# A change to a kernel

A Trainium2 kernel in raw Bass. Each change is traced through the code before it is run; then its result is given, and at the end why.

## The inputs

From the reference program:

~~~python
D_MODEL = 1024
BATCH = 1
SEQ = 512
DEPTH = 2
DEC_BATCH = 8
DEC_SEQ = 1
PAST_LEN = 1024
PAGE_SIZE = 128
N_MIXERS = 2
N_SWA_LAYERS = (DEPTH + 1) // 2
N_SSM_LAYERS = DEPTH // 2
HEAD_DIM = 64
N_HEADS = D_MODEL // HEAD_DIM
N_KV_HEADS = 4
GQA_GROUP = N_HEADS // N_KV_HEADS
WINDOW = 128
ATTN_BLOCK = WINDOW
CACHE_WIN = min(WINDOW, PAST_LEN)
PROMPT_WIN = min(WINDOW, SEQ)
SSM_GROUP = 16
N_SSM_GROUPS = D_MODEL // SSM_GROUP
SSM_STATE = 64
D_FF = 2816
CONV_W = 3
RMS_EPS = 1e-6
DT_MIN = 1e-3
DT_MAX = 1e-1
kernel_name = "swa_sink_s5_convffn_hybrid_step"
F32 = jnp.float32
~~~

The reference program's inputs, by name, type and shape:

~~~text
x_prompt: float32 [1, 512, 1024]
x_sample: float32 [8, 1, 1024]
cache_k: float32 [1, 8, 128, 4, 64]
cache_v: float32 [1, 8, 128, 4, 64]
state_ssm_re: float32 [1, 8, 64, 64]
state_ssm_im: float32 [1, 8, 64, 64]
state_conv: float32 [2, 8, 2, 5632]
norm_mix: float32 [2, 1024]
norm_ffn: float32 [2, 1024]
w_qkv: float32 [1, 1024, 1536]
w_o: float32 [1, 1024, 1024]
q_norm: float32 [1, 64]
k_norm: float32 [1, 64]
sinks: float32 [1, 16]
ssm_a_re: float32 [1, 64, 64]
ssm_a_im: float32 [1, 64, 64]
ssm_log_dt: float32 [1, 64]
ssm_b_re: float32 [1, 64, 64, 16]
ssm_b_im: float32 [1, 64, 64, 16]
ssm_c_re: float32 [1, 64, 16, 64]
ssm_c_im: float32 [1, 64, 16, 64]
ssm_d: float32 [1, 1024]
w_glu: float32 [1, 1024, 2048]
w_up: float32 [2, 1024, 5632]
conv_w: float32 [2, 3, 5632]
conv_b: float32 [2, 5632]
w_down: float32 [2, 2816, 1024]
~~~

## The kernel

This version passes the check below. Parts that the changes do not touch are left out, as marked.

~~~python
import math
from contextlib import ExitStack
import concourse.bass as bass
from concourse import mybir
ALU = mybir.AluOpType
ACT = mybir.ActivationFunctionType
AX = mybir.AxisListType
F32 = mybir.dt.float32
F32R = mybir.dt.float32r
BF16 = mybir.dt.bfloat16
P = 128
D, SEQ, NS = 1024, 512, 8
TOK = SEQ + NS
HALF = TOK // 2
KT = D // P
FF, F2 = 2816, 5632
NPAIR = FF // P // 2
# ... lines 18 to 21 left out
CH = 8
NC = SEQ // CH
GP = GROUPS // 2
JQ = 4
NJ = GP // JQ
# ... lines 27 to 32 stand in the diff
for _l in range(2):
    if _l:
        STAGES.append(("glu", "wglu", 0, 16, KT))
    for _h in range(2):
        STAGES.append((f"up{_l}{_h}", "wup", (_l * 2 + _h) * 2 * NPAIR, 2 * NPAIR, KT))
        STAGES.append((f"dn{_l}{_h}", "wdn", (_l * 2 + _h) * KT, KT, NPAIR))
BASE, _u = {}, 0
for _s in STAGES:
    BASE[_s[0]] = _u
    _u += _s[3]
ORDER = [s[0] for s in STAGES]
INFO = {s[0]: s for s in STAGES}
NORM_OF = {"qkv": 0, "up00": 1, "up10": 3}
PREPARES = {"wo": 1, "dn01": 2, "glu": 3}
# ... lines 47 to 52 left out
def trunk_program(nc, i, o):
    with ExitStack() as ctx:
        sems = {}
        def sem(name):
            if name not in sems:
                sems[name] = ctx.enter_context(nc.semaphore(name))
            return sems[name]
        cur = [(nc.sbuf_base + 63) // 64 * 64]
        def place(name, cols, dt=F32, at=None):
            size = (cols * (2 if dt == BF16 else 4) + 31) // 32 * 32
            off = cur[0] if at is None else at
            if at is None:
                cur[0] += size
            t = nc.alloc_sbuf_tensor_at(name, [P, cols], dt, offset=off)
            return t, off
        x, _ = place("x", KT * TOK)
        w_raw, w_hi, w_lo = [], [], []
        for b in range(2):
            w_raw.append(place(f"w_raw{b}", NPAIR * P)[0])
            w_hi.append(place(f"w_hi{b}", NPAIR * P, F32R)[0])
# ... lines 73 to 80 stand in the diff
        XW = NC + NS + 1
        UW = NC + 2 * NS
        YW = NC + NS
        cur[0] += 4 * (GROUPS * UW + 2 * GP * XW)
        qkvT, _ = place("qkvT", 12 * TOK, at=D1)
        vtok, _ = place("vtok", NB * 256, at=D1 + 48 * TOK)
        vc, _ = place("vc", NS * 256, at=D1 + 48 * TOK + 4096)
        kc, _ = place("kc", NS * 256, at=D0 + 8 * KT * TOK)
        new_rows, _ = place("new_rows", 512, at=D0 + 8 * KT * TOK + 8192)
        probs = [place(f"probs{b}", NB * 256, at=HX + 4096 * b)[0] for b in range(2)]
        probsT = [place(f"probsT{b}", 7 * P, at=HX + 8192 + 3584 * b)[0] for b in range(2)]
        ksT, _ = place("ksT", NS * 2 * P, at=HX + 15360)
        s_st, _ = place("s_st", P, at=HX + 23552)
        s_pr, _ = place("s_pr", P, at=HX + 24064)
        s_pT, _ = place("s_pT", P, at=HX + 24576)
        qk_rms, _ = place("qk_rms", TOK, at=HX + 25088)
        up_row = [place(f"up_row{b}", UCOL, at=D1 + 2112 * b)[0] for b in range(2)]
# ... lines 98 to 103 stand in the diff
        wst, _ = place("wst", GP * 2 * P, at=HX)
        yc = [place(f"yc{b}", CH * P, at=HX + 4 * CH * P * b)[0] for b in range(2)]
        u_in, _ = place("u_in", GROUPS * UW, at=D1)
        xst, _ = place("xst", GP * 2 * XW, at=D1 + 4 * GROUPS * UW)
        hg, _ = place("hg", KT * TOK, at=D1 + 4 * GROUPS * UW)
        z_hi, _ = place("z_hi", KT * TOK, F32R, at=D1)
        z_lo, _ = place("z_lo", KT * TOK, F32R, at=D1 + 4 * GROUPS * UW)
        glu_in = [place(f"glu_in{b}", TOK, at=D0 + 2112 * b)[0] for b in range(2)]
        glu_out, _ = place("glu_out", TOK, at=D0 + 4224)
        ones, _ = place("ones", P)
        head_mean, _ = place("head_mean", 2 * 2 * QK - 2)
        ident, _ = place("ident", P)
        ident16, _ = place("ident16", P, BF16)
        masks, _ = place("masks", 1024, BF16)
        gains, _ = place("gains", 4 * KT)
        qk_gain, _ = place("qk_gain", 2)
        dskip, _ = place("dskip", GROUPS)
        step_sel, _ = place("step_sel", CH)
        rstd_u, _ = place("rstd_u", UW)
        sink, _ = place("sink", HEADS)
        nsink, _ = place("nsink", HEADS)
        sink_row, _ = place("sink_row", 1)
        nsink_row, _ = place("nsink_row", 1)
        eps, _ = place("eps", 1)
        soft, _ = place("soft", 2 * 16)
        s_soft, _ = place("s_soft", 8)
        sq = [place(f"sq{b}", TOK)[0] for b in range(2)]
        sqs, _ = place("sqs", TOK)
        rstd, _ = place("rstd", TOK)
        cw, _ = place("cw", 44 * 3)
        cb, _ = place("cb", 44)
        cbuf, _ = place("cbuf", 2 * 44 * NS)
        pre, _ = place("pre", 44 * NS)
        crow, _ = place("crow", 44 * 10)
        h0, _ = place("h0", 2 * GP * NS)
        ah0, _ = place("ah0", 2 * GP * NS)
        x_fin, _ = place("x_fin", 2 * GP)
        mag8, _ = place("mag8", GP)
        rec, REC = place("rec", JQ * 2 * P)
        ptmp, _ = place("ptmp", 2 * JQ * 64)
        bb, BB = place("bb", 2 * GP * GC)
        cc, CC = place("cc", 2 * GP * GC)
        NL = 9
        pw, _ = place("pw", NL * 2 * 2 * GP)
        ccd, _ = place("ccd", 4 * JQ * 2 * 2 * GC, at=BB)
        rsb = [sq[1], sqs]
        skip_d, _ = place("skip_d", GROUPS * GC, at=REC)
        vrot = [place(f"vrot{b}", JQ * NC, at=REC + 1024 * b)[0] for b in range(2)]
        vtmp = [place(f"vtmp{b}", JQ * NC, at=REC + 2048 + 1024 * b)[0] for b in range(2)]
        zst = [place(f"zst{b}", 2 * JQ * NC, at=CC + 2048 * b)[0] for b in range(2)]
        head_rows, _ = place("head_rows", QK * P, at=D0 + 16384)
        prm, _ = place("prm", 16 * GP, at=D0 + 8192)
        braw, _ = place("braw", 2 * GP * GC, at=D0)
        btmp, _ = place("btmp", 2 * GP * GC, at=D0 + 4096)
        assert cur[0] <= nc.sbuf_usable_end, (cur[0], nc.sbuf_usable_end)
        ps = ctx.enter_context(nc.psum_tensor("ps", [P, 8, 512], F32))
        def scratch(name, shape):
            return nc.dram_tensor(name, shape, F32).ap()
        g_scr = scratch("g_scr", (NJ, P, JQ * 2 * P))
        c_scr = scratch("c_scr", (NJ, P, JQ * 2 * P))
        e_scr = scratch("e_scr", (NJ, P, 2 * JQ * NC))
        h_scr = scratch("h_scr", (D, TOK))
        def tiles(t, k, n=1, w=TOK):
            return t[:, bass.ds(k * w, n * w)]
        def halves(ap):
            return ap.rearrange("p (h n) -> p h n", h=2)
# ... lines 170 to 175 stand in the diff
        sq_done, sqs_done = sem("sq_done"), sem("sqs_done")
        hx_hi_done, hx_ready = sem("hx_hi_done"), sem("hx_ready")
        stat_done, sd_done, rstd_done = sem("stat_done"), sem("sd_done"), sem("rstd_done")
        op_ready, hid_ready = sem("op_ready"), sem("hid_ready")
# ... lines 180 to 182 left out
        silu_done, hid_prod, hid_hi_done = sem("silu_done"), sem("hid_prod"), sem("hid_hi_done")
# ... lines 184 to 186 left out
        def loop(eng, n, first, body):
            for k in range(first):
                body(k)
            with eng.Fori(first, n) as k:
# ... lines 191 to 194 left out
        def by_step(ap):
            return ap.rearrange("p (c s) -> p s c", s=CH)
# ... lines 197 to 199 left out
        def _(sp):
            def load_unit(stage, n):
                name, w, row, _, kt = INFO[stage]
                for b in range(2):
                    u = BASE[stage] + 2 * n + b
                    sp.wait_ge(lo_done, u + 1)
                    src = i[w][bass.ds(row + 2 * n + b, 1)].rearrange("o p c -> (o p) c")
                    sp.dma_start(w_raw[b][:, 0:kt * P], src).then_inc(w_in[b], 16)
            def load_stage(stage, first=0):
                with sp.Fori(first, INFO[stage][3] // 2) as n:
                    load_unit(stage, n)
# ... lines 211 to 256 left out
            store(o["k_prompt"], tiles(qkvT, 8, 2).rearrange("p (k t) -> p k t", k=2)[:, :, SEQ - P:SEQ])
            store(o["v_prompt"], tiles(qkvT, 10, 2).rearrange("p (k t) -> p k t", k=2)[:, :, SEQ - P:SEQ])
# ... lines 259 to 263 left out
            def conv_out(layer):
                sp.wait_ge(crow_done, 44 * (layer + 1))
                store(o["conv_rows"][layer], crow[:])
                store(o["conv_second"][layer], cbuf[:, 44 * NS:2 * 44 * NS])
            sp.wait_ge(sem("scr_out"), 16 * 3 * NJ)
# ... lines 269 to 280 left out
            sp.wait_ge(units_done, BASE["dn01"] + 2)
            for j in range(NJ):
                sp.dma_start(wst[:, j * 1024:(j + 1) * 1024], g_scr[j]).then_inc(sem("g_in"), 16)
            sp.wait_ge(sem("u_zeroed"), 1)
            for k in range(KT):
                if k % 2 == 0:
                    load_unit(*(("dn01", 2 + k // 2) if k < 4 else ("glu", k // 2 - 2)))
                sp.wait_ge(sem("h_done"), k + 1)
                sp.dma_start(h_scr[k * P:(k + 1) * P, :], tiles(hg, k)).then_inc(sem(f"h_out{k % 2}"), 16)
                if k >= 1:
                    u_tile(k - 1)
            def load_step(j):
# ... lines 293 to 297 left out
                sp.dma_start(recs[j % 2][:], c_scr[j]).then_inc(sem(f"c_in{j % 2}"), 16)
            u_tile(KT - 1)
            sp.wait_ge(units_done, BASE["glu"] + 2)
            load_step(0)
            load_step(1)
            for h in range(2):
                sp.wait_ge(sem("rsb_full"), h + 1)
                sp.wait_ge(sem("toep_zeroed"), h + 1)
                for t in range(CH):
                    n, c = GC * (t + 1), CH * h + t
                    sp.dma_start(toep[0:n, c * 512:(c + 1) * 512],
                                 rsb[h][P - n:P, 0:512]).then_inc(sem(f"toep_in{h}"), 16)
            for j in range(2, NJ):
                load_step(j)
            conv_out(0)
            sp.wait_ge(sem("x_fin_done"), NJ)
            sp.wait_ge(sem("v_used"), NJ)
# ... lines 315 to 321 left out
            for s in ("up10", "dn10", "up11", "dn11"):
                load_stage(s)
            conv_out(1)
            for m in range(KT):
                sp.wait_ge(evac, BASE["dn11"] + m + 3)
                store(o["yT"][m * P:(m + 1) * P, :], tiles(x, m))
            sp.wait_ge(out_done, n_out[0])
        @block.gpsimd
        def _(pool):
# ... lines 331 to 337 left out
            def pre_rows():
# ... lines 339 to 344 left out
                after(pool.tensor_tensor(p3, p3, c3[:, 0], ALU.add))
# ... lines 346 to 351 left out
            def cmul(j, o_re, o_im, a_re, a_im, b_re, b_im, n, conj=False):
# ... lines 353 to 357 left out
                after(tt(o_re, t0, t1, ALU.add if conj else ALU.subtract), j)
                after(tt(t0, a_im, b_re, ALU.mult), j)
                after(tt(t1, a_re, b_im, ALU.mult), j)
                after(tt(o_im, t0, t1, ALU.subtract if conj else ALU.add), j)
            def power(level, kind, j, n):
                res = []
                for ri in range(2):
                    at = ((level * 2 + ri) * 2 + kind) * GP
                    res.append(pw[:, bass.ds(at + j * JQ, JQ)].rearrange("p (q o) -> p q o", o=1)
                               .to_broadcast([P, JQ, n]))
                return res
            def tables(j):
                done[0] = start
                base_step = 0
                r5 = rec[:].rearrange("p (q r s c) -> p q r s c", q=JQ, r=2, s=CH)
                r4 = rec[:].rearrange("p (q r n) -> p q r n", q=JQ, r=2)
                def seed(src, s):
                    for ri in range(2):
                        v = src[:, bass.ds(ri * GP * GC + j * JQ * GC, JQ * GC)].rearrange(
                            "p (q c) -> p q c", q=JQ)
                        after(pool.tensor_copy(r5[:, :, ri, s, :], v), j)
                def blk(ri, s, n):
                    return r4[:, :, ri, s * GC:(s + n) * GC]
                seed(bb, CH - 1)
                for lev, dst, src, n in ((0, 6, 7, 1), (1, 4, 6, 2), (2, 0, 4, 4)):
                    pr, pi = power(lev, 0, j, n * GC)
                    cmul(j, blk(0, dst, n), blk(1, dst, n), blk(0, src, n), blk(1, src, n), pr, pi, n * GC)
                pool.dma_start(g_scr[bass.ds(j, 1)].rearrange("o p c -> (o p) c"), rec[:]).then_inc(scr, 16)
                pool.wait_ge(scr, 48 * j + 16)
                seed(cc, 0)
                pr, pi = power(0, 0, j, GC)
                cmul(j, blk(0, 1, 1), blk(1, 1, 1), blk(0, 0, 1), blk(1, 0, 1), pr, pi, GC, True)
                for ri in range(2):
                    after(pool.tensor_copy(r5[:, :, ri, 0, :], r5[:, :, ri, 1, :]), j)
                for lev, dst, src, n in ((0, 1, 0, 1), (1, 2, 0, 2), (2, 4, 0, 4)):
                    pr, pi = power(lev, 0, j, n * GC)
                    cmul(j, blk(0, dst, n), blk(1, dst, n), blk(0, src, n), blk(1, src, n), pr, pi,
                         n * GC, True)
                pool.dma_start(c_scr[bass.ds(j, 1)].rearrange("o p c -> (o p) c"), rec[:]).then_inc(scr, 16)
                pool.wait_ge(scr, 48 * j + 32)
                e4 = rec[:, 0:2 * JQ * NC].rearrange("p (r q c) -> p r q c", r=2, q=JQ)
                for ri, v in enumerate(power(3, 1, j, 1)):
                    after(pool.tensor_copy(e4[:, ri, :, 0:1], v), j)
                for lev in range(6):
                    n = 1 << lev
# ... lines 403 to 405 left out
                pool.dma_start(e_scr[bass.ds(j, 1)].rearrange("o p c -> (o p) c"),
                               rec[:, 0:2 * JQ * NC]).then_inc(scr, 16)
                pool.wait_ge(scr, 48 * j + 48)
                assert done[0] - start == per[0], done[0] - start
            scr = sem("scr_out")
            per[0] = 2 * 4 + 6 * (3 + 1 + 3 + 6)
            for j in range(NJ):
                tables(j)
            done[0] = start + NJ * per[0]
# ... lines 415 to 426 left out
            pool.wait_ge(hid_ready, 2 * NPAIR)
# ... lines 428 to 431 left out
            pool.wait_ge(units_done, BASE["glu"] + 2)
            for h in range(2):
                pool.memset(toep[:, h * CH * 512:(h + 1) * CH * 512], 0.0).then_inc(sem("toep_zeroed"), 1)
# ... lines 435 to 445 left out
            for j in range(NJ):
# ... lines 447 to 455 left out
                after(tt(out[:, :, 0, :], t0, t1, ALU.subtract))
                tt(t0, z[:, 1], e[:, 0], ALU.mult)
                after(tt(t1, z[:, 0], e[:, 1], ALU.mult))
                tt(out[:, :, 1, :], t0, t1, ALU.add).then_inc(sem("x_done"), 1)
# ... lines 460 to 465 left out
        def _(act):
            def split(u, b, kt):
                act.wait_ge(w_in[b], 8 * (u - b) + 16)
                act.wait_ge(units_done, u + 1)
                act.activation(w_hi[b][:, 0:kt * P], w_raw[b][:, 0:kt * P], ACT.Copy).then_inc(hi_done, 1)
            def norm_in(n, k, b, slots=2):
                if not (n == 0 and isinstance(k, int) and k < 2):
                    act.wait_ge(sqs_done, n * KT + k + 1 - slots)
                act.activation(sq[b][:], tiles(x, k), ACT.Square).then_inc(sq_done, 1)
                if n in HX_NORM:
                    act.activation(tiles(hx_hi, k), tiles(x, k), ACT.Copy,
                                   scale=gains[:, bass.ds(n * KT + k, 1)]).then_inc(hx_hi_done, 1)
                if n == 2:
                    g = gains[:, bass.ds(n * KT + k, 1)]
                    act.activation(hg[:, bass.ds(k * TOK, SEQ)].rearrange("p (s c) -> p s c", s=CH),
                                   by_step(x[:, bass.ds(k * TOK, SEQ)]), ACT.Copy, scale=g)
                    act.activation(hg[:, bass.ds(k * TOK + SEQ, NS)], x[:, bass.ds(k * TOK + SEQ, NS)],
                                   ACT.Copy, scale=g).then_inc(sem("h_done"), 1)
            def norm_sd(n):
                act.wait_ge(stat_done, n + 1)
                act.activation(halves(sq[0][:]), misc[0], ACT.Sqrt, bias=eps[:]).then_inc(sd_done, 1)
            def stage(name, work, last_k=None):
                n = INFO[name][3] // 2
                kt = INFO[name][4]
                nxt = ORDER.index(name) + 1
                k_next = STAGES[nxt][4] if nxt < len(STAGES) else None
                def body(it, k):
                    for b in range(2):
                        u = BASE[name] + 2 * it + b
                        waits_norm = name in NORM_OF and isinstance(it, int) and it == 0 and b == 0
                        if waits_norm and name == "qkv":
                            norm_sd(0)
                        if k:
                            split(u + 2, b, k)
                        if waits_norm and name != "qkv":
                            norm_sd(NORM_OF[name])
                        work(it, b, u)
                first = n - 1 if name == "qkv" else 1 if name[:2] == "up" else 0
                for it in range(first):
                    body(it, kt)
                if first < n - 1:
                    with act.Fori(first, n - 1) as it:
                        body(it, kt)
                body(n - 1, k_next)
            act.wait_ge(sem("gains_in"), 16)
            act.wait_ge(sem("eps_set"), 1)
            for k in range(KT):
                act.wait_ge(sem(f"x_in{k // 2 * 2}"), 16)
                norm_in(0, k, k % 2)
# ... lines 515 to 527 left out
            stage("qkv", prepare)
            act.wait_ge(consts_in, 16 * 18)
            for t in range(QK):
                act.wait_ge(evac, BASE["qkv"] + t + 3)
                if t >= 2:
                    act.wait_ge(sem("qk_summed"), t - 1)
                act.activation(sq[t % 2][:], tiles(qkvT, t), ACT.Square).then_inc(sem("qk_sq"), 1)
            act.wait_ge(sem("qk_summed"), QK)
            act.activation(halves(qk_rms[0:2 * QK, :]), ps[0:2 * QK, 4:6, 0:HALF], ACT.Sqrt,
                           bias=eps[0:2 * QK, :]).then_inc(sem("qk_sd"), 1)
            act.wait_ge(sem("v_turned"), 1)
            act.activation(vtok[:].rearrange("p (b c) -> p b c", b=2), ps[:, 0:2, :],
                           ACT.Copy).then_inc(sem("vtok_done"), 1)
            act.wait_ge(sem("ks_turned"), 1)
            act.activation(ksT[:].rearrange("p (b t) -> p b t", t=P)[:, :, 0:P - 1],
                           ps[:, 4:8, :].rearrange("p b (m t) -> p (b m) t", t=P)[:, :, 0:P - 1],
                           ACT.Copy).then_inc(sem("ksT_done"), 1)
# ... lines 545 to 558 left out
            act.activation(s_st[:].rearrange("p (m e g) -> p e m g", e=2, g=4),
                           ps[:, 4:6, 0:64].rearrange("p e (m g) -> p e m g", g=4),
                           ACT.Copy).then_inc(sem("s_st_done"), 1)
# ... lines 562 to 568 left out
            act.activation(s_pT[:], ps[:, 7, 0:P], ACT.Copy).then_inc(sem("s_pT_done"), 1)
            act.wait_ge(sem("s_out"), 1)
            act.activation(op_hi[:].rearrange("p (k t) -> p k t", k=KT)[:, :, SEQ:TOK],
                           ps[:, 5, 0:NS * KT].rearrange("p (n k) -> p k n", n=NS),
                           ACT.Copy).then_inc(sem("o_hi"), 1)
            def attn_turn(a):
# ... lines 575 to 577 left out
                act.activation(probsT[a % 2][:, 0:512], ps[:, 4, :], ACT.Copy).then_inc(sem("pT_act"), 1)
            def attn_out(a):
                if a % 2:
                    act.wait_ge(sem("pv_done"), a + 1)
                    act.activation(tiles(op_hi, a // 2)[:, 0:SEQ], ps[:, 6 + (a // 2) % 2, :],
                                   ACT.Copy).then_inc(sem("o_hi"), 1)
# ... lines 584 to 590 left out
            def residual(n):
                def work(it, b, u):
                    act.wait_ge(evac, u + 3)
                    norm_in(n, 2 * it + b, b)
                return work
            def ffn(layer, half):
                tb = 44 * layer
# ... lines 598 to 604 stand in the diff
                    act.activation(crow[:, bass.ds(t * 10, 10)], up_row[b][:, UCOL - 10:UCOL],
                                   ACT.Copy).then_inc(crow_done, 1)
                    if not (hb == 0 and isinstance(it, int) and it == 0):
                        act.wait_ge(hid_prod, hb + it)
                    act.activation(conv[b][:], up_row[b][:, 2:UCOL], ACT.Identity,
                                   scale=cw[:, bass.ds(t * 3 + 2, 1)],
                                   bias=cb[:, bass.ds(t, 1)]).then_inc(conv_first, 1)
                    if b == 0:
                        if not isinstance(it, int) or it > 0:
                            hid_hi_of(it - 1)
                        act.wait_ge(conv_done, 2 * (hb + it) + 1)
                        if not (hb == 0 and isinstance(it, int) and it == 0):
                            act.wait_ge(hid_prod, hb + it)
                        act.activation(silu_g[:], conv[0][:], ACT.Silu).then_inc(silu_done, 1)
                if layer == 0 and half == 0:
                    act.wait_ge(sem("attn_stored"), 1)
                if layer == 1 and half == 0:
                    act.wait_ge(crow_out, 1)
# ... lines 623 to 629 stand in the diff
            norm_sd(2)
            for j in range(NJ):
                act.wait_ge(sem("resp_done"), j + 1)
                act.activation(wst[:, j * 1024:j * 1024 + 512], ps[:, 2 * (j % 2), :],
                               ACT.Copy).then_inc(sem("wst_act"), 1)
                if j % 4 == 3:
                    h = j // 4
                    act.activation(rsb[h][:, 0:512], ps[:, 6 + h, :], ACT.Copy).then_inc(sem("rsb_done"), 1)
            for j in range(NJ + 1):
                if j >= 1:
                    c0 = (j - 1) * TOK
                    act.wait_ge(sem("z_turned"), j)
                    act.activation(z_hi[:, c0:c0 + SEQ].rearrange("p (c b s) -> p b s c", b=2, s=CH // 2),
                                   turned, ACT.Copy)
                    act.activation(z_hi[:, c0 + SEQ:c0 + TOK], ps[:, 6, 0:NS], ACT.Copy).then_inc(sem("z_hi"), 1)
                if j == NJ:
# ... lines 646 to 649 left out
                for e in range(2):
                    ins = act.activation(
                        yc[j % 2][0:YW, :].rearrange("n (t q f c) -> n q t f c", t=CH, q=JQ, f=2)[:, :, :, e, :],
                        ps[0:YW, 4 + e, :].rearrange("n (q t c) -> n q t c", q=JQ, t=CH),
                        ACT.Gelu_apprx_tanh)
                ins.then_inc(sem("yc_done"), 1)
            def glu(it, b, u):
                if b == 1:
                    act.wait_ge(units_done, u + 3)
                    act.wait_ge(evac, u + 2)
                    act.activation(halves(glu_in[1][:]), acc(1), ACT.Tanh, scale=0.5).then_inc(sem("tanh_done"), 1)
                    act.wait_ge(sem("glu_done"), it + 1)
                    norm_in(3, it, 0, slots=1)
            stage("glu", glu)
# ... lines 664 to 666 left out
        def _(dve):
# ... lines 668 to 673 left out
            def split(u, b, kt):
                dve.wait_ge(hi_done, u + 1)
                dve.tensor_tensor(w_lo[b][:, 0:kt * P], w_raw[b][:, 0:kt * P],
                                  w_hi[b][:, 0:kt * P].bitcast(F32), ALU.subtract).then_inc(lo_done, 1)
            def norm_in(n, k, b, first=False):
                dve.wait_ge(sq_done, n * KT + k + 1)
                if first:
                    dve.tensor_copy(sqs[:], sq[b][:]).then_inc(sqs_done, 1)
                else:
                    dve.wait_ge(sqs_done, n * KT + k)
                    dve.tensor_tensor(sqs[:], sqs[:], sq[b][:], ALU.add).then_inc(sqs_done, 1)
                if n in HX_NORM:
                    dve.wait_ge(hx_hi_done, HX_NORM[n] * KT + k + 1)
                    dve.scalar_tensor_tensor(tiles(hx_lo, k), tiles(x, k), gains[:, bass.ds(n * KT + k, 1)],
                                             tiles(hx_hi, k).bitcast(F32), ALU.mult,
                                             ALU.subtract).then_inc(hx_ready, 1)
# ... lines 690 to 693 left out
            def stage(name, take, work=None):
                n = INFO[name][3] // 2
                kt = INFO[name][4]
                nxt = ORDER.index(name) + 1
                k_next = STAGES[nxt][4] if nxt < len(STAGES) else None
                def body(it, k):
                    for b in range(2):
                        u = BASE[name] + 2 * it + b
                        waits_norm = name in NORM_OF and isinstance(it, int) and it == 0 and b == 0
                        if waits_norm:
                            if name != "qkv":
                                split(u + 2, b, k)
                            norm_rstd(NORM_OF[name])
                        if take:
                            take(it, b, u)
                        if k and (not waits_norm or name == "qkv"):
                            split(u + 2, b, k)
                        if work:
                            work(it, b, u)
                first = n - 1 if name == "qkv" else 1 if name[:2] == "up" or name in PREPARES else 0
                for it in range(first):
                    body(it, kt)
                if first < n - 1:
                    with dve.Fori(first, n - 1) as it:
                        body(it, kt)
                body(n - 1, k_next)
            dve.memset(eps[:], EPS).then_inc(sem("eps_set"), 1)
            dve.sem_inc(lo_done, 2)
            dve.sem_inc(evac, 2)
# ... lines 723 to 812 left out
            def qkv(it, b, u):
                dve.wait_ge(units_done, u + 3)
                dve.tensor_tensor(halves(tiles(qkvT, 2 * it + b)), acc(b), halves(rstd[:]),
                                  ALU.mult).then_inc(evac, 1)
# ... lines 817 to 822 left out
            for t in range(QK):
                dve.wait_ge(sem("qk_spread"), t + 1)
                g = 0 if t < 8 else 1
                stt(halves(tiles(qkvT, t)), halves(tiles(qkvT, t)), qk_gain[:, g:g + 1], misc[t % 2], ALU.mult,
# ... lines 827 to 830 left out
            dve.tensor_copy(ksT[:].rearrange("p (n k t) -> p n k t", n=NS, k=2)[:, :, :, P - 1:P],
                            tiles(qkvT, 8, 2).rearrange("p (k t o) -> p t k o", k=2, o=1)[:, SEQ:TOK]
# ... lines 833 to 842 left out
            def attn_norm(a):
# ... lines 844 to 846 left out
                after(tt(s[:, 8:12], s[:, 8:12], s[:, 12:16], ALU.add))
# ... lines 848 to 859 left out
            after(tt(s_soft[:, 4:5], s_soft[:, 2:3], s_soft[:, 3:4], ALU.add))
# ... lines 861 to 865 left out
            tt(op_lo[:].rearrange("p (k t) -> p k t", k=KT)[:, :, SEQ:TOK], sc,
               op_hi[:].bitcast(F32).rearrange("p (k t) -> p k t", k=KT)[:, :, SEQ:TOK],
               ALU.subtract).then_inc(op_ready, 1)
# ... lines 869 to 873 left out
            def attn_out(a):
                if a % 2:
                    j = a // 2
                    dve.wait_ge(sem("o_hi"), j + 2)
                    tt(tiles(op_lo, j)[:, 0:SEQ], ps[:, 6 + j % 2, :], tiles(op_hi, j)[:, 0:SEQ].bitcast(F32),
                       ALU.subtract).then_inc(op_ready, 1)
# ... lines 880 to 888 left out
            def residual(name, n=None):
                def take(it, b, u):
                    m = 2 * it + b
                    dve.wait_ge(units_done, u + 3)
                    tt(halves(tiles(x, m)), acc(b), halves(tiles(x, m)), ALU.add).then_inc(evac, 1)
                def work(it, b, u):
                    if n is not None:
                        dve.wait_ge(evac, u + 3)
                        norm_in(n, 2 * it + b, b, isinstance(it, int) and it == 0 and b == 0)
                stage(name, take, work)
            def ffn(layer, half):
                hb = (2 * layer + half) * NPAIR
                if half == 0:
                    dve.wait_ge(sem("pre_done"), layer + 1)
                    if layer == 0:
                        dve.wait_ge(sem("attn_stored"), 1)
                    for b in range(2):
                        ins = dve.memset(up_row[b][:, 0:2], 0.0)
                    after(ins)
# ... lines 908 to 915 stand in the diff
                    if not (hb == 0 and isinstance(it, int) and it == 0):
                        dve.wait_ge(conv_first, n - 1)
                        dve.wait_ge(conv_done, n - 1)
                    tt(halves(up_row[b][:, 2:UCOL]), acc(b), halves(rstd[:]), ALU.mult).then_inc(evac, 1)
                def work(it, b, u):
                    t = 2 * it + b + 22 * half
                    n = 2 * (hb + it) + b
                    dve.wait_ge(evac, u + 3)
                    dve.wait_ge(conv_first, n + 1)
                    c = conv[b]
                    stt(c[:, 0:SEQ], up_row[b][:, 0:SEQ], cw[:, bass.ds(t * 3, 1)], c[:, 0:SEQ],
                        ALU.mult, ALU.add).then_inc(conv_part, 1)
                    tt(c[:, SEQ:TOK], c[:, SEQ:TOK], pre[:, bass.ds(t * NS, NS)], ALU.add)
                    dve.wait_ge(conv_part, n + 1)
                    stt(c[:, 0:SEQ], up_row[b][:, 1:1 + SEQ], cw[:, bass.ds(t * 3 + 1, 1)], c[:, 0:SEQ],
                        ALU.mult, ALU.add).then_inc(conv_done, 1)
                    if b == 0:
                        if not isinstance(it, int) or it > 0:
                            hid_lo_of(it - 1)
                    else:
                        dve.wait_ge(silu_done, hb + it + 1)
                        dve.wait_ge(conv_done, n + 1)
                        if not (hb == 0 and isinstance(it, int) and it == 0):
                            dve.wait_ge(hid_ready, hb + it)
# ... lines 940 to 946 stand in the diff
            tt(skip_d[:].rearrange("p (g c) -> p g c", c=GC),
               dskip[:].rearrange("p (g o) -> p g o", o=1).to_broadcast([P, GROUPS, GC]),
               ident[:, P - GC:P].rearrange("p (o c) -> p o c", o=1).to_broadcast([P, GROUPS, GC]),
               ALU.mult).then_inc(sem("skip_made"), 1)
            sel = rstd_u[:, NS:NS + NC]
            per_step = rstd[:, 0:SEQ].rearrange("p (c s) -> p s c", s=CH)
            u3 = u_in[:].rearrange("p (g c) -> p g c", g=GROUPS)
            def scale_u(k):
                v = u3[:, CH * k:CH * (k + 1), :]
                tt(v, v, rstd_u[:].rearrange("p (o c) -> p o c", o=1).to_broadcast([P, CH, UW]),
                   ALU.mult).then_inc(sem("u_ready"), 1)
            for j in range(NJ):
# ... lines 959 to 968 left out
                if j == 4:
# ... lines 970 to 972 left out
                    for s in range(1, CH):
                        after(stt(sel, per_step[:, s], step_sel[:, s:s + 1], sel, ALU.mult, ALU.add))
                if j >= 5:
                    dve.wait_ge(sem("u_in"), 16 * (CH + 2) * KT)
                    scale_u(j - 5)
                if j % 4 == 3:
# ... lines 979 to 981 left out
                    tt(rsb[h][:, 0:512], rsb[h][:, 0:512], skip_d[:, h * 512:(h + 1) * 512],
                       ALU.add).then_inc(sem("rsb_full"), 1)
# ... lines 984 to 986 left out
            def z_part(j):
# ... lines 988 to 991 left out
                tt(z_lo[:, c0:c0 + SEQ].rearrange(in_steps, b=2, s=CH // 2), turned,
                   z_hi[:, c0:c0 + SEQ].bitcast(F32).rearrange(in_steps, b=2, s=CH // 2), ALU.subtract)
                tt(z_lo[:, c0 + SEQ:c0 + TOK], ps[:, 6, 0:NS],
                   z_hi[:, c0 + SEQ:c0 + TOK].bitcast(F32), ALU.subtract).then_inc(op_ready, 1)
            a4 = ah0[:].rearrange("p (r q n) -> p r q n", r=2, q=GP)
            for j in range(NJ):
# ... lines 998 to 1006 left out
                after(tt(vr[0], vt[0], vt[1], ALU.add))
                tt(vt[0], v[1][:, :, 0:NC], e[:, 0], ALU.mult)
                after(tt(vt[1], v[0][:, :, 0:NC], e[:, 1], ALU.mult))
                after(tt(vr[1], vt[0], vt[1], ALU.subtract))
                for ri in range(2):
                    ins = tt(a4[:, ri, JQ * j:JQ * (j + 1), :], v[ri][:, :, NC:NC + NS],
                             a4[:, ri, JQ * j:JQ * (j + 1), :], ALU.add)
# ... lines 1014 to 1016 left out
                for ri in range(2):
                    for q in range(JQ):
                        at = (ri * JQ + q) * NC
                        ins = dve.tensor_tensor_scan(
                            zst[b][:, at:at + NC],
                            mag8[:, JQ * j + q:JQ * j + q + 1].to_broadcast([P, NC]),
                            vrot[ri][:, q * NC:(q + 1) * NC], 0.0, ALU.mult, ALU.add)
# ... lines 1024 to 1027 left out
            for j in range(NJ - 3, NJ):
                z_part(j)
            def glu(it, b, u):
                dve.wait_ge(units_done, u + 3)
                if b == 0:
                    dve.tensor_copy(halves(glu_in[0][:]), acc(0)).then_inc(evac, 1)
                    dve.wait_ge(evac, u + 3)
                else:
                    dve.wait_ge(sem("tanh_done"), it + 1)
                    stt(glu_out[:], glu_in[1][:], 1.0, glu_in[0][:], ALU.add, ALU.mult).then_inc(evac, 1)
                    dve.wait_ge(evac, u + 3)
                    stt(tiles(x, it), glu_out[:], 0.5, tiles(x, it), ALU.mult, ALU.add).then_inc(sem("glu_done"), 1)
                    dve.wait_ge(sem("glu_done"), it + 1)
                    norm_in(3, it, 0, isinstance(it, int) and it == 0)
            stage("glu", None, glu)
# ... lines 1043 to 1045 left out
        def _(pe):
            def unit(stage, n, b, hi, lo, kwait=None):
                kt = INFO[stage][4]
                u = BASE[stage] + 2 * n + b
                pe.wait_ge(lo_done, u + 3)
                pe.wait_ge(evac, u + 1)
                for k in range(kt):
                    if kwait:
                        pe.wait_ge(kwait[0], kwait[1] + k + 1)
                    wh, wl = w_hi[b][:, k * P:(k + 1) * P], w_lo[b][:, k * P:(k + 1) * P]
                    for h in range(2):
                        c0 = k * TOK + h * HALF
                        xh, xl = hi[:, c0:c0 + HALF], lo[:, c0:c0 + HALF]
                        out = ps[:, 2 * b + h, 0:HALF]
                        pe.matmul(out, wh, xh, start=(k == 0), stop=False)
# ... lines 1061 to 1066 stand in the diff
                    ins = pe.matmul(misc[0][:, h], ones[:], sqs[:, h * HALF:(h + 1) * HALF],
                                    start=True, stop=True)
                ins.then_inc(stat_done, 1)
            def stage(name, hi, lo, ready):
                if name == "qkv":
                    norm_stat(0)
                unit(name, 0, 0, hi, lo, ready)
                if name in NORM_OF and name != "qkv":
                    norm_stat(NORM_OF[name])
                unit(name, 0, 1, hi, lo)
                with pe.Fori(1, INFO[name][3] // 2) as n:
                    for b in range(2):
                        unit(name, n, b, hi, lo)
            pe.sem_inc(units_done, 2)
            pe.wait_ge(consts_in, 16 * 18)
            stage("qkv", hx_hi, hx_lo, (hx_ready, 0))
            pe.wait_ge(sd_done, 1)
            for t in range(QK):
                pe.wait_ge(sem("qk_sq"), t + 1)
                for h in range(2):
                    ins = pe.matmul(ps[0:2 * QK, 4 + h, 0:HALF],
                                    head_mean[:, 2 * (QK - 1 - t):2 * (QK - 1 - t) + 2 * QK],
                                    sq[t % 2][:, h * HALF:(h + 1) * HALF], start=(t == 0), stop=(t == QK - 1))
                ins.then_inc(sem("qk_summed"), 1)
            def spread(t):
# ... lines 1092 to 1094 left out
                for h in range(2):
                    ins = pe.matmul(misc[t % 2][:, h], head_rows[0:2 * QK, t * P:(t + 1) * P],
                                    qk_rms[0:2 * QK, h * HALF:(h + 1) * HALF], start=True, stop=True)
# ... lines 1098 to 1101 left out
            pe.wait_ge(evac, BASE["wo"] + 2)
# ... lines 1103 to 1121 left out
            def scores(a):
# ... lines 1123 to 1130 left out
                for bank in range(2):
                    pe.matmul(ps[:, 2 * b + bank, :], ident16[:], masks[:, bank * 512:(bank + 1) * 512],
                              start=True, stop=False, skip_group_check=True)
                    for blk in (2 * bank, 2 * bank + 1):
# ... lines 1135 to 1137 left out
                        ins = pe.matmul(ps[:, 2 * b + bank, c1 - w:c1],
                                        qkvT[r, (4 * p + g) * TOK + blk * P:(4 * p + g) * TOK + (blk + 1) * P],
                                        qkvT[r, (8 + p) * TOK + k0 * P:(8 + p) * TOK + k0 * P + w],
                                        start=False, stop=(blk % 2 == 1), skip_group_check=True)
# ... lines 1142 to 1207 left out
                if a + 2 < HEADS:
                    scores(a + 2)
                pv(a)
# ... lines 1211 to 1219 stand in the diff
                g4 = wst[:, j * 1024:(j + 1) * 1024].rearrange("p (q r n) -> p q r n", q=JQ, r=2)
                if j == 0:
                    pe.wait_ge(sem("g_in"), 16 * NJ)
# ... lines 1223 to 1251 left out
            def outputs(j):
                pe.wait_ge(sem(f"c_in{j % 2}"), 16 * (j // 2 + 1))
                pe.wait_ge(sem("x_done"), j + 1)
                if j == 0:
                    pe.wait_ge(sem("toep_in0"), 16 * CH)
                    pe.wait_ge(sem("x_seeded"), 1)
                    pe.wait_ge(sem("rsb_done"), 2)
                if j == NJ // 2:
                    pe.wait_ge(sem("toep_in1"), 16 * CH)
# ... lines 1261 to 1263 left out
                t3 = toep[:].rearrange("p (h t g c) -> p h t g c", h=2, t=CH, c=GC)
# ... lines 1265 to 1277 left out
            def turn_outputs(j):
# ... lines 1279 to 1281 left out
                for t in range(CH):
# ... lines 1283 to 1285 left out
            pe.wait_ge(sem("wst_act"), NJ)
            pe.wait_ge(sem("wst_dve"), NJ)
            for j in range(NJ + 3):
                if j < NJ:
                    states_in(j)
                if j >= 3:
                    turn_outputs(j - 3)
                if 2 <= j < NJ + 2:
# ... lines 1294 to 1302 stand in the diff
    from concourse import mybir as _mybir
    from concourse.bass_utils import run_bass_kernel_spmd as _run
    a = {k: np.asarray(v) for k, v in inputs.items()}
    f = a["x_prompt"].dtype
# ... lines 1307 to 1314 left out
    d["wup"] = a["w_up"].reshape(2, KT, P, 2, 2 * NPAIR, P).transpose(0, 4, 3, 2, 1, 5).reshape(-1, P, KT * P)
    d["wdn"] = a["w_down"].reshape(2, 2, NPAIR, P, KT, P).transpose(0, 1, 4, 3, 2, 5).reshape(-1, P, NPAIR * P)
# ... lines 1317 to 1331 left out
    d["dskip"] = np.tile(a["ssm_d"][0].reshape(GROUPS, GC).T, (CH, 1))
    d["step_sel"] = np.kron(np.eye(CH), np.ones((GC, 1))).astype(f)
# ... lines 1334 to 1351 left out
    arrays, ins, res = {}, {}, {}
# ... lines 1353 to 1355 left out
        ins[name] = nc.dram_tensor(f"in_{name}", v.shape, _mybir.dt.from_np(v.dtype), kind="ExternalInput").ap()
# ... lines 1357 to 1372 left out
~~~

## The check

Each version is built for the chip and then run in the instruction-level simulator with its race detector on. The run must end, and the outputs must be finite and agree with the reference within bounds. A version can fail by a data race, a semaphore race, a deadlock, NaN or inf, wrong values, a read of memory that it has not written, or a refusal by the build. The simulator fills memory that was never written with NaN and refuses most reads of bytes that still belong to an earlier tile.

## Change 1, to the kernel above

~~~diff
--- before.py
+++ after.py
@@ -27,6 +27,10 @@
 EPS = 1e-6
 SCALE = HD ** -0.5
 UCOL = 2 + TOK
+LA = 86
+LC = HALF - LA
+WA, WC = HALF + LA, 2 * LC
+WX = 2 * WA + WC
 MAGIC = 12582912.0
 PI = math.pi
 STAGES = [("qkv", "wqkv", 0, 12, KT), ("wo", "wo", 0, 8, KT)]
@@ -73,8 +77,7 @@
             w_lo.append(place(f"w_lo{b}", NPAIR * P, F32R)[0])
         hx_hi, HX = place("hx_hi", KT * TOK, F32R)
         hx_lo, _ = place("hx_lo", KT * TOK, F32R)
-        hid_hi, D0 = place("hid_hi", NPAIR * TOK, F32R)
-        hid_lo, _ = place("hid_lo", NPAIR * TOK, F32R)
+        hid_x, D0 = place("hid_x", NPAIR * WX, F32R)
         op_hi, _ = place("op_hi", KT * TOK, F32R, at=D0)
         op_lo, _ = place("op_lo", KT * TOK, F32R, at=D0 + 4 * KT * TOK)
         D1 = cur[0]
@@ -98,6 +101,7 @@
         conv = [place(f"conv{b}", TOK, at=D1 + 4224 + 2112 * b)[0] for b in range(2)]
         silu_g, _ = place("silu_g", TOK, at=D1 + 8448)
         hid, _ = place("hid", TOK, at=D1 + 10560)
+        lo_part = [place(f"lo_part{b}", TOK, at=D1 + 12672 + 2112 * b)[0] for b in range(2)]
         toep, _ = place("toep", CH * GROUPS * GC, at=D0)
         recs = [place(f"recs{b}", JQ * 2 * P, at=D0 + 32768 + 4096 * b)[0] for b in range(2)]
         rots = [place(f"rots{b}", 2 * JQ * NC, at=D0 + 40960 + 2048 * b)[0] for b in range(2)]
@@ -170,6 +174,14 @@
         def acc(u):
             return ps[:, 2 * u:2 * u + 2, 0:HALF]
         misc = [ps[:, 4:6, 0:HALF], ps[:, 6:8, 0:HALF]]
+        def hid_row(k):
+            return hid_x[:, bass.ds(k * WX, WX)]
+        def hid_hi(k):
+            return hid_row(k)[:, 0:2 * WA].rearrange("p (h n) -> p h n", h=2)[:, :, 0:HALF]
+        def hid_lo_near(k):
+            return hid_row(k)[:, 0:2 * WA].rearrange("p (h n) -> p h n", h=2)[:, :, HALF:WA]
+        def hid_lo_far(k):
+            return hid_row(k)[:, 2 * WA:WX].rearrange("p (h n) -> p h n", h=2)
         w_in = [sem("w_in0"), sem("w_in1")]
         hi_done, lo_done = sem("w_hi_done"), sem("w_lo_done")
         units_done, evac = sem("units_done"), sem("evac")
@@ -598,7 +610,7 @@
                 hb = (2 * layer + half) * NPAIR
                 def hid_hi_of(it):
                     act.wait_ge(hid_prod, hb + it + 1)
-                    act.activation(tiles(hid_hi, it), hid[:], ACT.Copy).then_inc(hid_hi_done, 1)
+                    act.activation(hid_hi(it), halves(hid[:]), ACT.Copy).then_inc(hid_hi_done, 1)
                 def up(it, b, u):
                     t = 2 * it + b + 22 * half
                     act.wait_ge(evac, u + 3)
@@ -623,7 +635,17 @@
                     act.wait_ge(conv_in, 96)
                 stage(f"up{layer}{half}", up)
                 hid_hi_of(NPAIR - 1)
-                stage(f"dn{layer}{half}", residual(2) if (layer, half) == (0, 1) else (lambda it, b, u: None))
+                def down(it, b, u):
+                    act.wait_ge(units_done, u + 3)
+                    act.wait_ge(evac, u + 1)
+                    part = halves(lo_part[b][:])
+                    act.activation(part[:, :, 0:LA], ps[:, 2 * b:2 * b + 2, HALF:WA], ACT.Copy)
+                    act.activation(part[:, :, LA:HALF], ps[:, 4 + b, 0:WC].rearrange("p (h n) -> p h n", h=2),
+                                   ACT.Copy).then_inc(sem("lo_copied"), 1)
+                    if (layer, half) == (0, 1):
+                        act.wait_ge(evac, u + 3)
+                        norm_in(2, 2 * it + b, b)
+                stage(f"dn{layer}{half}", down)
             stage("wo", residual(1))
             ffn(0, 0)
             ffn(0, 1)
@@ -908,8 +930,9 @@
                 def hid_lo_of(it):
                     dve.wait_ge(hid_hi_done, hb + it + 1)
                     dve.wait_ge(hid_prod, hb + it + 1)
-                    tt(tiles(hid_lo, it), hid[:], tiles(hid_hi, it).bitcast(F32),
-                       ALU.subtract).then_inc(hid_ready, 1)
+                    hi, h2 = hid_hi(it).bitcast(F32), halves(hid[:])
+                    tt(hid_lo_near(it), h2[:, :, 0:LA], hi[:, :, 0:LA], ALU.subtract)
+                    tt(hid_lo_far(it), h2[:, :, LA:HALF], hi[:, :, LA:HALF], ALU.subtract).then_inc(hid_ready, 1)
                 def take(it, b, u):
                     n = 2 * (hb + it) + b
                     dve.wait_ge(units_done, u + 3)
@@ -940,7 +963,19 @@
                         tt(hid[:], silu_g[:], c[:], ALU.mult).then_inc(hid_prod, 1)
                 stage(f"up{layer}{half}", take, work)
                 hid_lo_of(NPAIR - 1)
-                residual(f"dn{layer}{half}", 2 if (layer, half) == (0, 1) else None)
+                def add_down(it, b, u):
+                    m = 2 * it + b
+                    units = 8 * (2 * layer + half) + m
+                    dve.wait_ge(units_done, u + 3)
+                    tt(halves(tiles(x, m)), acc(b), halves(tiles(x, m)), ALU.add).then_inc(sem("hi_added"), 1)
+                    dve.wait_ge(sem("lo_copied"), units + 1)
+                    dve.wait_ge(sem("hi_added"), units + 1)
+                    tt(tiles(x, m), lo_part[b][:], tiles(x, m), ALU.add).then_inc(evac, 1)
+                def next_norm(it, b, u):
+                    if (layer, half) == (0, 1):
+                        dve.wait_ge(evac, u + 3)
+                        norm_in(2, 2 * it + b, b, isinstance(it, int) and it == 0 and b == 0)
+                stage(f"dn{layer}{half}", add_down, next_norm)
             residual("wo", 1)
             ffn(0, 0)
             ffn(0, 1)
@@ -1061,6 +1096,31 @@
                         pe.matmul(out, wh, xl, start=False, stop=False)
                         ins = pe.matmul(out, wl, xh, start=False, stop=(k == kt - 1))
                 ins.then_inc(units_done, 1)
+            def down_unit(stage, n, b, kwait=None):
+                kt = INFO[stage][4]
+                u = BASE[stage] + 2 * n + b
+                pe.wait_ge(lo_done, u + 3)
+                pe.wait_ge(evac, u + 1)
+                for k in range(kt):
+                    if kwait:
+                        pe.wait_ge(kwait[0], kwait[1] + k + 1)
+                    wh, wl = w_hi[b][:, k * P:(k + 1) * P], w_lo[b][:, k * P:(k + 1) * P]
+                    row = hid_x[:, k * WX:(k + 1) * WX]
+                    for h in range(2):
+                        pe.matmul(ps[:, 2 * b + h, 0:WA], wh, row[:, h * WA:(h + 1) * WA],
+                                  start=(k == 0), stop=False, skip_group_check=True)
+                    pe.matmul(ps[:, 4 + b, 0:WC], wh, row[:, 2 * WA:WX],
+                              start=(k == 0), stop=(k == kt - 1), skip_group_check=True)
+                    for h in range(2):
+                        ins = pe.matmul(ps[:, 2 * b + h, 0:HALF], wl, row[:, h * WA:h * WA + HALF],
+                                        start=False, stop=(k == kt - 1), skip_group_check=True)
+                ins.then_inc(units_done, 1)
+            def down_stage(name, ready):
+                down_unit(name, 0, 0, ready)
+                down_unit(name, 0, 1)
+                with pe.Fori(1, INFO[name][3] // 2) as n:
+                    for b in range(2):
+                        down_unit(name, n, b)
             def norm_stat(n):
                 pe.wait_ge(sqs_done, KT * (n + 1))
                 for h in range(2):
@@ -1211,9 +1271,9 @@
             pe.wait_ge(op_ready, 9)
             stage("wo", op_hi, op_lo, (op_ready, 1))
             stage("up00", hx_hi, hx_lo, (hx_ready, KT))
-            stage("dn00", hid_hi, hid_lo, (hid_ready, 0))
+            down_stage("dn00", (hid_ready, 0))
             stage("up01", hx_hi, hx_lo, None)
-            stage("dn01", hid_hi, hid_lo, (hid_ready, NPAIR))
+            down_stage("dn01", (hid_ready, NPAIR))
             norm_stat(2)
             pe.wait_ge(evac, BASE["glu"] + 2)
             for j in range(NJ):
@@ -1294,9 +1354,9 @@
                     outputs(j - 2)
             stage("glu", z_hi, z_lo, (op_ready, 9))
             stage("up10", hx_hi, hx_lo, (hx_ready, 2 * KT))
-            stage("dn10", hid_hi, hid_lo, (hid_ready, 2 * NPAIR))
+            down_stage("dn10", (hid_ready, 2 * NPAIR))
             stage("up11", hx_hi, hx_lo, None)
-            stage("dn11", hid_hi, hid_lo, (hid_ready, 3 * NPAIR))
+            down_stage("dn11", (hid_ready, 3 * NPAIR))
 def kernel(**inputs):
     import numpy as np
     import concourse.bacc as _bacc
~~~

### Trace

1. Hunks in order.
- Constants LA=86, LC=174, WA=346, WC=348, WX=1040.
- `hid_hi` and `hid_lo` become one `hid_x` at D0.
- `lo_part[b]` is placed at D1+12672+2112b.
- Views over `hid_x` are added.
- ACT `hid_hi_of` writes through the new view.
- ACT `down` copies banks 2b, 2b+1 (columns 260:346) and bank 4+b to `lo_part[b]`, with semaphore `lo_copied`.
- DVE `hid_lo_of` writes two pieces.
- DVE `add_down` and `next_norm` use `hi_added`, `lo_copied` and `evac`.
- PE `down_unit` and `down_stage` use banks 2b, 2b+1 and 4+b.
- The four dn calls are replaced.

2. Size of `hid_x`. NPAIR = 2816/128/2 = 11, so it takes 11*1040*4 = 45760 bytes. The old pair took 2*11*520*4 = 45760, and 22880 is a multiple of 32. D1 therefore does not move, and no space is added.

3. Indices of a row. Columns 0:260 are hi of half 0 and 260:346 are lo columns 0:86. Columns 346:606 are hi of half 1 and 606:692 its near lo. Columns 692:866 and 866:1040 are the two far lo parts of 174. `row[:, h*WA:(h+1)*WA]` at h=1 is 346:692, and `row[:, h*WA:h*WA+HALF]` at h=1 is 346:606. The three matmul groups give wh*hi+wl*hi in columns 0:260, wh*lo near in 260:346 and wh*lo far in bank 4+b. ACT reassembles 0:86 and 86:260 per half into `lo_part`, whose flat order equals that of `x`. The algebra is right.

4. Accumulation flags. For bank 2b+h at k=0, the first matmul has start=True over 346 columns, and the wl matmul follows with start=False onto set bits in 0:260. At k=10 columns 260:346 end with stop=False. The Trainium skill's PSUM page states that the last flag has no effect on the bits, and `skip_group_check=True` is given. Output widths 346 and 348 fit one 512-column bank. This closes.

5. Reuse of bank 4+b. Does `norm_stat` on `misc[0]` (banks 4, 5) meet it? `norm_stat(1)` is read by `norm_sd(1)`, and DVE needs that rstd before any up00 evac, while dn00 waits evac. `norm_stat(2)` waits `sqs_done` 24, which needs the last dn01 evac, and `add_down` waits `lo_copied` before evac. Between units, `down_unit` waits evac u+1, which with the initial 2 means unit u-2 is evacuated. These are ordered.

6. Counting semaphores. `lo_copied` after unit m of stage s is 8s+m+1, and DVE waits `units + 1` with units = 8*(2*layer+half)+m. First: 1. Last: 8*3+7+1 = 32. `hi_added` has the same counts. ACT's `evac, u+1` is satisfied by DVE work before this unit, so there is no cycle. In dn01 ACT waits evac u+3 only after its own `lo_copied`. No deadlock.

7. Same-bank reads by two engines. ACT does `act.wait_ge(units_done, u + 3)` and `act.wait_ge(evac, u + 1)`, then reads `ps[:, 2 * b:2 * b + 2, HALF:WA]`. DVE does `dve.wait_ge(units_done, u + 3)` and reads `acc(b)`, banks 2b and 2b+1. Does anything order these two reads? DVE's `lo_copied` wait comes after its `acc(b)` read, and ACT has no wait on `hi_added`. In most bodies ACT's `split(u+2, ...)` of 1024 or 1408 columns comes first, which only delays it. In dn11's last body `k_next` is None, so no split runs and both engines are released by the same `units_done`. The skill's PSUM page says two engines on one bank and quadrant collide even for reads at disjoint columns. A bank conflict follows, unordered on every unit and near-simultaneous on the last two.

8. `lo_part` in D1. It covers D1+12672 to D1+16864. Its neighbour `hid` ends at D1+12640, so those two are disjoint. What else is at D1? `u_in` is placed at D1 with GROUPS*UW columns. UW = 64+16 = 80 and GROUPS = 1024/16 = 64, giving 20480 bytes, so `u_in` covers both `lo_part` buffers.

9. Is `u_in` live while dn01 uses `lo_part`? SP waits only `units_done` at BASE["dn01"]+2, `u_zeroed`, and `h_done` k+1 per tile, then runs `u_tile(k - 1)`. `h_done` comes from ACT's `norm_in(2, ...)` inside dn01. By `scale_u`, tile k holds groups 8k to 8k+7, which is 2560 bytes. Tile 4 is 10240..12800 and tile 5 is 12800..15360. After unit 5, SP may issue tile 4, while ACT writes `lo_part[0]` (12672..14752) for unit 6. After unit 6, tile 5 may be issued while unit 7 writes `lo_part[1]` from 14784. The body of `u_tile` is left out, but no printed wait holds it until `lo_part` is last read.

10. The zeroing of `u_in`. Pool has `pool.wait_ge(hid_ready, 2 * NPAIR)`, satisfied at the end of up01, and `u_zeroed` is signalled near there (the lines are left out). In the old code `hid` was the last live D1 buffer at that point. Now dn01's `lo_part` writes come after it, and for units 0 and 1 no printed wait ties ACT to Pool. This is a second unordered overlap in SBUF.

11. dn00, dn10 and dn11. In dn00, `qkvT` is dead by `attn_stored`, and in dn10 `z_hi` was read by glu before up10. Those uses of `lo_part` are clear of other D1 tenants.

12. Weighing. The data flow, counts and flags hold. Two faults stand: ACT and DVE reading the same banks unordered from dn00 on, and `lo_part` overlapping `u_in` in dn01 with zeroing and DMA writes in flight. The overlap would also corrupt values, but unordered accesses are met first by the race detector. The forecast is a data race.

Verdict before the run: it fails with a data race (chance of passing: 4 in 100).

### Result

The version failed with a data race.

~~~text
PsumBankConflict: PSUM bank conflict (core 0): DVE READ(ps) and the earlier Activation READ(ps) both use PSUM bank 0, partitions 0-31, and nothing orders them: the earlier instruction is Activation instruction #271 and engine DVE is only synchronized with Activation instructions through #269.
Prior Instruction I-2835 : ACT Activation wait:S[evac]>=R[Activation_tmp_2832] out=[dt.float32@lo_part0_81_set:[[520, 128], [260, 2], [1, 86]]] in=[dt.float32@ps_set+260:[[4096, 128], [512, 2], [1, 86]], 0, 1, 0] func=ActivationFunctionType.Copy 
Current Instruction I-4450 : DVE TensorTensor out=[dt.float32@x_49_set:R[DVE_tmp_4455][[4160, 128], [1, 520]]] in=[dt.float32@ps_set:[[4096, 128], [512, 2], [1, 260]], dt.float32@x_49_set:R[DVE_tmp_4455][[4160, 128], [1, 520]]] op=AluOpType.add  update:S[hi_added]++1
~~~

## Trying a fix

Step 7 found it: Activation #271 and DVE's add into `x` read bank 0 unordered, DVE knowing Activation only through #269. ACT must wait for `hi_added` between bank copies. Steps 9 and 10 name `lo_part` under `u_in`; in dn01 the idle `rstd` can serve instead.

~~~diff
--- before.py
+++ after.py
@@ -639,7 +639,10 @@
                     act.wait_ge(units_done, u + 3)
                     act.wait_ge(evac, u + 1)
-                    part = halves(lo_part[b][:])
-                    act.activation(part[:, :, 0:LA], ps[:, 2 * b:2 * b + 2, HALF:WA], ACT.Copy)
+                    low = rstd if (layer, half) == (0, 1) else lo_part[b]
+                    part = halves(low[:])
                     act.activation(part[:, :, LA:HALF], ps[:, 4 + b, 0:WC].rearrange("p (h n) -> p h n", h=2),
+                                   ACT.Copy)
+                    act.wait_ge(sem("hi_added"), 8 * (2 * layer + half) + 2 * it + b + 1)
+                    act.activation(part[:, :, 0:LA], ps[:, 2 * b:2 * b + 2, HALF:WA],
                                    ACT.Copy).then_inc(sem("lo_copied"), 1)
                     if (layer, half) == (0, 1):
@@ -971,5 +974,6 @@
                     dve.wait_ge(sem("lo_copied"), units + 1)
                     dve.wait_ge(sem("hi_added"), units + 1)
-                    tt(tiles(x, m), lo_part[b][:], tiles(x, m), ALU.add).then_inc(evac, 1)
+                    low = rstd if (layer, half) == (0, 1) else lo_part[b]
+                    tt(tiles(x, m), low[:], tiles(x, m), ALU.add).then_inc(evac, 1)
                 def next_norm(it, b, u):
                     if (layer, half) == (0, 1):
~~~

The bank reads now run DVE, then ACT, and `lo_copied` orders DVE's next unit. DVE signals `hi_added` before waiting for `lo_copied`, so no cycle arises; counts run 1 to 32. In dn01 one `rstd` suffices, since ACT waits `evac, u + 3` before the next unit, and norm 2 rewrites it only afterwards. No space is added. The remaining risk is a left-out reader of `rstd`, or another fault hidden by the first; a pass is likely. Chance of passing: 84 in 100.

The patched version passed the check.

The pass confirms that the wait on `hi_added` orders the two bank reads, which cures that fault; the patched version was not run on a chip. The near copy gives up its overlap with DVE's add, as it must, while the far copy keeps its own. The move to `rstd` in dn01 was not tested alone, and its being idle rests partly on left-out lines.

## Why change 1 failed

The Trainium skill's PSUM page decides the case: two engines may not access one bank and quadrant at once, reads against reads and disjoint columns included. Before the change only DVE read the down-projection's banks, through `acc(b)`, and ACT took no part of the result from PSUM. A chip would be exposed too: by that page, overlapping reads raise `PSUM_COLLISION` and return wrong data. Whether they overlap in time on a chip was not run.

The trace in hindsight. Step 7 decided it, and the message bears out its unordered pair. Steps 2, 3, 4 and 6 hold as well: 45760 bytes for `hid_x`, the row indices, the accumulation flags and final counts of 32.

Steps 9 and 10 found a second overlap, `lo_part` with `u_in` during dn01. Step 9 is false in two points. SP does not wait only on the three semaphores it lists: `load_unit` also waits on `lo_done`. For k = 6 it loads glu units 2 and 3, and the wait for unit 3 needs the split of glu unit 1, which DVE runs after its `take` of dn01's unit 7. Tile 5 is issued after that wait, so it cannot meet unit 7's write of `lo_part[1]`. The waits before tile 4 do not cover unit 6, so that part of the step stands on the printed lines. What is left of steps 9 and 10 rests partly on the left-out body of `u_tile` and the left-out zeroing, and no run settles it. The patched version does not have that overlap: dn01 uses `rstd` alone, while the other halves keep `lo_part`. One buffer is enough there because ACT's wait on `evac` at `u + 3`, before `norm_in`, comes after DVE's last read of it and before the next unit's copies.

To carry over. When a change lets a second engine read or write a PSUM bank and quadrant that another engine also uses, look for waits that order the two accesses, directly or through other engines. A common wait on the producing matmul does not order two readers, and disjoint columns do not keep them apart.
